# A change to a kernel

A Trainium2 kernel in raw Bass. Each change is traced through the code before it is run; then its result is given, and at the end why.

## The inputs

From the reference program:

~~~python
D_MODEL = 1024
BATCH = 1
SEQ = 512
DEPTH = 1
CHUNK = 64
EPS = 1e-6
NEG = -1e30
SWA_HEADS = 8
SWA_KV_HEADS = 2
SWA_HEAD_DIM = 64
SWA_WINDOW = 128
SWA_WINDOW_CHUNKS = SWA_WINDOW // CHUNK
MLA_HEADS = 8
MLA_Q_RANK = 256
MLA_KV_RANK = 128
MLA_NOPE_DIM = 64
MLA_ROPE_DIM = 32
MLA_V_DIM = 64
MLA_Q_BLOCK = 128
ROPE_THETA = 10000.0
SWA_Q_COLS = SWA_HEADS * SWA_HEAD_DIM
SWA_KV_COLS = SWA_KV_HEADS * SWA_HEAD_DIM
IN_COLS = SWA_Q_COLS + 2 * SWA_KV_COLS + MLA_Q_RANK + MLA_KV_RANK + MLA_ROPE_DIM
D_MIX = SWA_HEADS * SWA_HEAD_DIM + MLA_HEADS * MLA_V_DIM
PEER_HEADS = 8
PEER_N_KEYS = 128
PEER_N_EXPERTS = PEER_N_KEYS * PEER_N_KEYS
PEER_KEY_DIM = 128
PEER_TOPK = 16
PEER_TOKEN_BLOCK = 128
kernel_name = "hybrid_swa_mla_peer_adaln_block"
_drawn_inputs = setup_inputs
def setup_inputs(seed: int = 0) -> dict:
    key = jax.random.key(seed)
    ks = jax.random.split(key, 24)
    f32 = jnp.float32
    L = DEPTH
    def nrm(k, shape, scale):
        return jax.random.normal(k, shape, f32) * scale
    def gain(k, shape):
        return 1.0 + 0.05 * jax.random.normal(k, shape, f32)
    x = jax.random.normal(ks[0], (BATCH, SEQ, D_MODEL), f32)
    c = jax.random.normal(ks[1], (BATCH, D_MODEL), f32)
    positions = (jnp.arange(SEQ, dtype=jnp.int32)[None, :]
                 + jax.random.randint(ks[2], (BATCH, 1), 0, 1024, dtype=jnp.int32))
    return {
        'x': x,
        'c': c,
        'positions': positions,
        'w_ada': nrm(ks[3], (L, D_MODEL, 6 * D_MODEL), 0.5 * D_MODEL ** -0.5),
        'b_ada': nrm(ks[4], (L, 6 * D_MODEL), 0.02),
        'norm1_g': gain(ks[5], (L, D_MODEL)),
        'norm2_g': gain(ks[6], (L, D_MODEL)),
        'w_in': nrm(ks[7], (L, D_MODEL, IN_COLS), D_MODEL ** -0.5),
        'swa_q_norm': gain(ks[8], (L, SWA_HEAD_DIM)),
        'swa_k_norm': gain(ks[9], (L, SWA_HEAD_DIM)),
        'swa_sinks': nrm(ks[10], (L, SWA_HEADS), 1.0),
        'mla_q_a_norm': gain(ks[11], (L, MLA_Q_RANK)),
        'mla_kv_a_norm': gain(ks[12], (L, MLA_KV_RANK)),
        'mla_w_uq': nrm(ks[13], (L, MLA_Q_RANK, MLA_HEADS * (MLA_NOPE_DIM + MLA_ROPE_DIM)), MLA_Q_RANK ** -0.5),
        'mla_w_ukv': nrm(ks[14], (L, MLA_KV_RANK, MLA_HEADS * (MLA_NOPE_DIM + MLA_V_DIM)), MLA_KV_RANK ** -0.5),
        'mla_q_norm': gain(ks[15], (L, MLA_NOPE_DIM + MLA_ROPE_DIM)),
        'mla_k_norm': gain(ks[16], (L, MLA_NOPE_DIM + MLA_ROPE_DIM)),
        'w_out': nrm(ks[17], (L, D_MIX, D_MODEL), D_MIX ** -0.5),
        'peer_w_query': nrm(ks[18], (L, D_MODEL, PEER_HEADS * PEER_KEY_DIM), D_MODEL ** -0.5),
        'peer_sub_keys': nrm(ks[19], (L, PEER_HEADS, 2, PEER_N_KEYS, PEER_KEY_DIM // 2), (PEER_KEY_DIM // 2) ** -0.5),
        'peer_u': nrm(ks[20], (L, PEER_N_EXPERTS, D_MODEL), D_MODEL ** -0.5),
        'peer_v': nrm(ks[21], (L, PEER_N_EXPERTS, D_MODEL), PEER_HEADS ** -0.5),
    }
def setup_inputs(seed=0):
    import zlib
    import numpy as np
    out = dict(_drawn_inputs(seed))
    spreads = {}
    factors = {'norm1_g': 4.591,
     'swa_q_norm': 6.842,
     'swa_k_norm': 7.026,
     'mla_q_a_norm': 8.0,
     'mla_kv_a_norm': 4.289,
     'mla_q_norm': 8.0,
     'mla_k_norm': 8.0,
     'norm2_g': 5.47}
    for name, (base, spread) in spreads.items():
        noise = np.random.default_rng([zlib.crc32(name.encode()), seed]).standard_normal(out[name].shape)
        drawn = base * np.exp(spread * noise) if base else spread * noise
        out[name] = __import__('jax').numpy.asarray(drawn.astype(out[name].dtype))
    for name, factor in factors.items():
        out[name] = (out[name] * factor).astype(out[name].dtype)
    return out
~~~

## The kernel

This version passes the check below. Parts that the changes do not touch are left out, as marked.

~~~python
import concourse.bass as bass
from concourse import mybir
from concourse.alu_op_type import AluOpType as ALU
from contextlib import ExitStack
F32 = mybir.dt.float32
F32R = mybir.dt.float32r
I32 = mybir.dt.int32
U32 = mybir.dt.uint32
ACT = mybir.ActivationFunctionType
X = mybir.AxisListType.X
P = 128
D = 1024
T = 512
KD = D // P
TT = T // P
EPS = 1e-6
NEG = -1e30
SH, SKV, SD = 8, 2, 64
SG = SH // SKV
MH, NOPE, ROPE, VD = 8, 64, 32, 64
QK = NOPE + ROPE
# ... lines 22 to 29 left out
PH, NK, KTOP, PD = 8, 128, 16, 64
NT = NK
HB = 4
# ... lines 33 to 35 left out
ND = TT - 1
XT = 32
XR = P // XT
# ... lines 39 to 46 stand in the diff
ROUND = 12582912.0
def slope(h):
    return 2.0 ** (-8.0 * (h + 1) / SH)
def build(nc, xT, c, positions, position_cols, w_ada, b_ada, norm1_g, norm2_g, w_in, swa_q_norm, swa_k_norm,
# ... lines 51 to 53 left out
    with ctx:
        def sem(name):
            return ctx.enter_context(nc.semaphore(name))
        BASE = 16512
        END = 229344
        def region(start, entries):
            out, at = [], start
            for name, shape, dt in entries:
                size = 4
                for s in shape[1:]:
                    size *= s
                out.append(nc.alloc_sbuf_tensor_at(name, shape, dt, offset=at))
                at += (size + 31) // 32 * 32
            assert at <= END, (name, at - END)
            return out, at
        (res, ident, ones, iota, cT, b_cols, ada, g1, g2, gs, eps), at0 = region(BASE, [
            ("res", [P, KD, T], F32),
# ... lines 71 to 74 left out
        (hT,), at2 = region(at1, [("hT", [P, KD, T], F32)])
        (oT,), _ = region(at1, [("oT", [P, KD, T], F32)])
        (m_late,), _ = region(at0, [("m_late", [P, 2, 2 * MH, QK], F32)])
        (wlo0, whi0, wlo2), _ = region(at0, [("wlo0", [P, KD, CH], F32R), ("whi0", [P, KD, CH], F32R), ("wlo2", [P, KD, CH], F32R)])
        (oTlo,), _ = region(at1, [("oTlo", [P, KD, T], F32R)])
        (z, qkc, wuq, wukv, kvm, m2, distm, pb, qkT, g_swa, g_cq, g_ckv, g_mla, trig, posq,
         posqf, ss, rz, mss, mrz, nm, sm, rsm, sinks, freq, ropet), _ = region(at2, [
# ... lines 82 to 84 left out
            ("distm", [P, TT, 256], F32), ("pb", [P, 4, 2, PW], F32), ("qkT", [P, 2 * MH, T], F32),
# ... lines 86 to 101 left out
        posk_i = kvm_flat[:, 0:T].bitcast(I32)
        posk = kvm_flat[:, T:2 * T]
        ang = kvm_flat[:, 1024:1024 + TT * 32].rearrange("p (t s f) -> p t s f", t=TT, s=2)
        turns = kvm_flat[:, 1280:1280 + TT * 32].rearrange("p (t s f) -> p t s f", t=TT, s=2)
        spare = [qkT[:].rearrange("p a t -> p (a t)")[:, 4096:8192].rearrange("p (k n) -> p k n", k=KD),
                 qkc[:].rearrange("p a g t -> p (a g t)").rearrange("p (k n) -> p k n", k=KD)]
        rstd1 = pb[:].rearrange("p a j k -> p (a j k)")[:, 0:T]
# ... lines 109 to 115 stand in the diff
        (whi1,), _ = region(at_h, [("whi1", [P, KD, CH], F32R)])
        (oThi,), _ = region(at2, [("oThi", [P, KD, T], F32R)])
# ... lines 118 to 132 stand in the diff
        at_c = max(at_t, at_a)
        at4 = at_c
        raw, at4 = region(at4, [(f"raw{b}", [P, D], F32) for b in range(3)])
        hi, at4 = region(at4, [(f"hi{b}", [P, D], F32R) for b in range(3)])
# ... lines 137 to 146 stand in the diff
        act_in, at5 = region(at5, [(f"act_in{b}", [P, TD], F32) for b in range(4)])
        cf, at5 = region(at5, [(f"cf{b}", [P, TD], F32) for b in range(2)])
        chi, at5 = region(at5, [(f"chi{b}", [P, TD], F32R) for b in range(4)])
        clo, at5 = region(at5, [(f"clo{b}", [P, TD], F32R) for b in range(4)])
        (y_tok,), at5 = region(at5, [("y_tok", [P, D], F32)])
        assert at5 <= at_t - 2 * SLOTS * 4 - 4 * (3 * SU + 2 * XT)
        ps = ctx.enter_context(nc.psum_tensor("ps", [P, 8, 512], F32))
# ... lines 154 to 159 stand in the diff
        c_in = sem("c_in")
        small_in = sem("small_in")
        up_in = sem("up_in")
# ... lines 163 to 212 left out
        x1_ready = sem("x1_ready")
# ... lines 214 to 218 left out
        h2_hi = sem("h2_hi")
        h2_split = sem("h2_split")
        sk_in = sem("sk_in")
        qp_ps = sem("qp_ps")
# ... lines 223 to 226 left out
        ijw_ready = sem("ijw_ready")
# ... lines 228 to 231 left out
        oh_used = sem("oh_used")
        g_sb = sem("g_sb")
        g_out = sem("g_out")
        s_copied = sem("s_copied")
        s_out = [sem(f"s_out{b}") for b in range(2)]
        s_in = sem("s_in")
        s_free = sem("s_free")
        eq_ready = sem("eq_ready")
# ... lines 240 to 245 stand in the diff
        spread_ready = sem("spread_ready")
        row_in = [sem(f"row_in{b}") for b in range(NROWS)]
        row_used = sem("row_used")
# ... lines 249 to 265 left out
        dve_step = sem("dve_step")
        act_step = sem("act_step")
        pool_step = sem("pool_step")
        weights_of = {"ada": w_ada, "in": w_in, "out": w_out, "query": peer_w_query}
# ... lines 270 to 295 left out
        def p_view(u, kind):
            if kind == "s":
                return pb[:, u % 4, :, :]
            return pb[:, u % 4, :, :].rearrange("p j k -> p (j k)")[:, 0:512].unsqueeze(1)
# ... lines 300 to 303 left out
        parts = {("out", 0): (whi0, wlo2), ("out", 1): (whi1, wlo0), ("query", 0): (whi0, wlo2), ("query", 1): (whi1, wlo0)}
# ... lines 305 to 307 left out
        build_at = {p: S0 + (p - 1) * (SEARCH + BUILD) + SEARCH for p in range(1, TT)}
        search_at = {p: build_at[p] - SEARCH for p in range(1, TT)}
        search_at[0] = 0
# ... lines 311 to 321 stand in the diff
        row_step = row_step[:SLOTS] + [tail_at + 2 + j // 3 for j in range(SU - SLOTS)] + \
            [more_at + 1 + j // 3 for j in range(EARLY)] + [NT + n for n in sums_at]
        assert len(row_step) == 2 * SU
        x_tok = ps[:, 4:6, :].rearrange("p a c -> p (a c)")
        v_rows = v_tiles.rearrange("n p d -> (n p) d")
        def group(p, i, half):
# ... lines 328 to 338 stand in the diff
            def load_chunk(n):
                at, before = slot[n]
                if before:
                    sp.wait_ge(chunk_used[at], before)
                _, w, j, cols = chunks[n]
                sp.dma_start(chunk(n)[:, :, 0:cols],
                             w[:, j * CH:j * CH + cols].rearrange("(k p) n -> p k n", p=P)).then_inc(chunk_in[at], 16)
            sp.dma_start(cT[:], c).then_inc(c_in, 16)
            sp.dma_start(res[:], xT).then_inc(x_in, 16)
# ... lines 348 to 351 left out
            sp.wait_ge(mt_ps, 4 * TT)
            load_chunk(place["out", 1])
            sp.wait_ge(o_sb, NU)
            for n in range(place["ada", 6], place["ada", 10]):
                load_chunk(n)
            sp.wait_ge(mix_ps, KD)
            sp.dma_start(skT[:], sub_keys).then_inc(sk_in, 16)
            def load_tile(m):
                if 3 <= m < NT + 3:
                    sp.wait_ge(u_lo, m - 2)
                elif m >= NT + 3:
                    sp.wait_ge(v_lo, m - NT - 2)
                src = u_tiles[m] if m < NT else v_tiles[m - NT]
                sp.dma_start(raw[m % 3][:], src).then_inc(t_in[m % 3], 16)
            load_chunk(place["ada", 10])
            for m in range(2):
# ... lines 368 to 373 stand in the diff
            def send_gates(p, part):
                sp.wait_ge(g_sb, p * 2 * BUILD + 2)
                part_ = slice(part * (NT // GP), (part + 1) * (NT // GP))
                sp.dma_start(gates[p - 1, :, part_, :], stage[:, part_, :]).then_inc(g_out, 16)
            def load_weights(n):
                if n >= 4:
                    sp.wait_ge(c_mul, n - 3)
                if n % GB == 0:
                    b = n // GB
                    sp.dma_start(gate[b % 2][:], gates[:, :, n:n + GB, :].rearrange("a p i t -> p a i t")).then_inc(gate_in[b % 2], 16)
                sp.wait_ge(a_out[n % 2], 16 * (n // 2 + 2))
                sp.dma_start(act_in[n % 4][:], gelus[n]).then_inc(act_back[n % 4], 16)
# ... lines 386 to 392 stand in the diff
                for p in range(2, TT):
                    if 0 <= m - 4 - search_at[p] < GP:
                        send_gates(p - 1, m - 4 - search_at[p])
                if m == build_at[TT - 1] + 6:
                    sp.wait_ge(more_ready, 1)
                    sp.dma_start(more[0], Ef[P - XT:P, :]).then_inc(more_out, 16)
                    sp.dma_start(more[1], IJW[P - XT:P, 2, :, :].rearrange("p h k -> p (h k)")).then_inc(more_out, 16)
                if m == build_at[TT - 1] + 8:
                    sp.wait_ge(more_out, 32)
                    sp.dma_start(E2[:].bitcast(F32), more[0].rearrange("t (r k) -> (t r) k", r=XR)).then_inc(more_in, 16)
                    sp.dma_start(wg[:, SLOTS:SU], more[1].rearrange("t (r k) -> (t r) k", r=XR)).then_inc(more_in, 16)
                if m == tail_at + 4:
                    sp.wait_ge(oh_used, NGROUPS + 2)
                    sp.wait_ge(g_out, 16 * GP * (ND - 1))
                    for n in range(4):
                        load_weights(n)
            for n in range(NT):
                if n + 2 < NT:
# ... lines 411 to 416 stand in the diff
            sp.wait_ge(out_done, 16 * KD)
        @block.gpsimd
        def _(pool):
            nc.gpsimd.memset(eps[:], EPS)
            nc.gpsimd.memset(ones[:], 1.0).then_inc(const, 1)
            nc.gpsimd.iota(iota[:], pattern=[[1, P]], base=0, channel_multiplier=0,
# ... lines 423 to 425 left out
            nc.gpsimd.affine_select(out=ident[:], in_=ident[:], compare_op=ALU.not_equal, fill=1.0, base=0,
                                    pattern=[[-1, P]], channel_multiplier=1).then_inc(const, 1)
            def sum_squares(out, squares, ready, done, count):
                for k in range(1, count):
# ... lines 430 to 432 left out
                    nc.gpsimd.tensor_tensor(out, squares[:, 0, :] if k == 1 else out, squares[:, k, :], ALU.add).then_inc(done, 1)
            sum_squares(rstd1, hT, sq1, sq1_sum, KD)
            for tt in range(TT):
# ... lines 436 to 439 left out
                nc.gpsimd.tensor_copy(mk[:, :, NOPE:QK],
                                      z[:, tt, Z_KR:Z_KR + ROPE].unsqueeze(1).to_broadcast([P, MH, ROPE])).then_inc(m_built, 1)
            sum_squares(rstd2[:], h2T, sq2, sq2_sum, KD - 1)
            def low_u(m):
                pool.wait_ge(t_hi, m + 1)
                nc.gpsimd.tensor_tensor(lo[m % 3][:], raw[m % 3][:], hi[m % 3][:].bitcast(F32), ALU.subtract).then_inc(u_lo, 1)
            def gather(g):
# ... lines 447 to 452 stand in the diff
                    pool.wait_ge(more_in, 32)
                table, slot_ = (u_rows, g) if g < SU else (v_rows, g - SU)
                at = E[:, slot_:slot_ + 1] if slot_ < SLOTS else E2[:, slot_ - SLOTS:slot_ - SLOTS + 1]
                nc.gpsimd.indirect_dma_start(rows[g % NROWS], None, table,
                                             bass.IndirectOffsetOnAxis(ap=at, axis=0)).then_inc(row_in[g % NROWS], 16)
            g = 0
            for m in range(NT):
                low_u(m)
                while g < 2 * SU and (row_step[g - NROWS] <= m - 3 if g >= NROWS else m >= S0 + 2):
                    gather(g)
                    g += 1
            while g < 2 * SU:
# ... lines 465 to 467 left out
        def _(act):
            steps = [0]
            def settled(ins):
                steps[0] += 1
                ins.then_inc(act_step, 1)
                act.wait_ge(act_step, steps[0])
# ... lines 474 to 490 left out
            for k in range(KD):
                nc.scalar.activation(hT[:, k, :], res[:, k, :], ACT.Square).then_inc(sq1, 1)
            act.wait_ge(const, 1)
            act.wait_ge(ms1, 1)
            nc.scalar.activation(rstd1, ps[:, 6, :], ACT.Sqrt, bias=eps[:], scale=1.0 / D).then_inc(sd1, 1)
            for k in range(KD):
                act.wait_ge(h_scaled, k + 1)
                nc.scalar.activation(hT[:, k, :], hT[:, k, :], ACT.Identity, bias=ada[:, k:k + 1]).then_inc(h_ready, 1)
# ... lines 499 to 589 left out
            def exponentials(u):
                kind, b, _, _ = units[u]
# ... lines 592 to 603 left out
            def copy_pt(u):
                kind, b, _, _ = units[u]
# ... lines 606 to 636 left out
            for k in range(KD):
                act.wait_ge(x1_ready, k + 1)
                nc.scalar.activation(h2T[:, k, :], res[:, k, :], ACT.Square).then_inc(sq2, 1)
                if k == 4:
                    high_w(("query", 0))
            act.wait_ge(ms2, 1)
# ... lines 643 to 649 stand in the diff
            for h in range(PH):
                act.wait_ge(qp_ps, h + 1)
                nc.scalar.activation(qpT[:, h, :], ps[:, h % 4, :], ACT.Copy).then_inc(qp_sb, 1)
# ... lines 653 to 661 left out
            act.wait_ge(h2_split, KD)
            for p in range(TT):
# ... lines 664 to 667 left out
                for f in range(4):
                    last = nc.scalar.activation(to[:, 4 * f:4 * f + 4, :],
                                                ps[:, 4 * (1 - p % 2) + f, :].rearrange("p (a n) -> p a n", n=NK), ACT.Copy)
# ... lines 671 to 676 left out
            def gelu(n):
                act.wait_ge(a_ps, n + 1)
                act.wait_ge(a_out[n % 2], 16 * (n // 2 + 1))
                nc.scalar.activation(act_out[n % 2][:], ps[:, DOT_BANKS[n % 2], 0:TD], ACT.Gelu).then_inc(gelu_done, 1)
                act.wait_ge(gelu_done, n + 3)
                act.dma_start(gelus[n], act_out[n % 2][:]).then_inc(a_out[n % 2], 16)
            def weigh_one_hot(p, i, half):
                q = group(p, i, half)
                if q == group(p, 0, 0):
                    act.wait_ge(w_ready, p)
                act.wait_ge(eq_ready, q + 1)
                for t in range(HB):
                    col = (2 * i + half) * HB + t
                    last = nc.scalar.activation(ohW[half][:, t, :], eqI[:, half, t, :], ACT.Copy, scale=wS[:, col:col + 1])
                last.then_inc(ohw_ready, 1)
            def copy_gates(p, i, half):
                q, col = group(p, i, half), (2 * i + half) * HB
                act.wait_ge(oh_used, q + 3)
                nc.scalar.activation(stage[:, :, col:col + HB],
                                     ps[:, 2 + half, :].rearrange("p (t i) -> p i t", t=HB), ACT.Copy).then_inc(g_sb, 1)
            def weights(p):
                act.wait_ge(best_ready, p + 1)
                nc.scalar.activation(eW[:], eW[:], ACT.Exp).then_inc(best_exp, 1)
# ... lines 700 to 704 left out
            high(2)
            for n in range(NT):
                if n >= 1:
# ... lines 708 to 724 stand in the diff
                    nc.scalar.activation(cc[:], aa[:], ACT.Gelu).then_inc(aa_gelu, 1)
                if n >= NT - 3:
                    high_c(n - (NT - 3))
# ... lines 728 to 733 left out
        def _(pe):
# ... lines 735 to 756 left out
            pe.sem_inc(oh_used, 2)
# ... lines 758 to 843 left out
            def scores(u):
# ... lines 845 to 850 left out
                if kind == "s":
                    rows = slice(sub * SD, (sub + 1) * SD)
# ... lines 853 to 860 left out
            def transposes(u):
                kind, b, _, _ = units[u]
# ... lines 863 to 869 left out
            def values(u):
# ... lines 871 to 875 left out
                for slot, j, _, kb in pt_slots(kind, b):
                    half = j if kind == "s" else sub % 2
# ... lines 878 to 895 left out
            def product(out, key, at, hi_of, lo_of):
                whi, wlo = parts[key]
                for k in range(KD):
                    nc.tensor.matmul(out, whi[:, k, at:at + P], hi_of(k), start=(k == 0), stop=False)
                    nc.tensor.matmul(out, whi[:, k, at:at + P], lo_of(k), start=False, stop=False)
                    last = nc.tensor.matmul(out, wlo[:, k, at:at + P], hi_of(k), start=False, stop=(k == KD - 1))
                return last
            def product4(key, hi_of, lo_of, hi_ready, lo_ready, w_count, done):
                whi, wlo = parts[key]
                for k in range(KD):
                    pe.wait_ge(hi_ready, k + 1)
                    for j in range(4):
                        nc.tensor.matmul(ps[:, j, :], whi[:, k, j * P:(j + 1) * P], hi_of(k), start=(k == 0), stop=False)
                    pe.wait_ge(lo_ready, k + 1)
                    for j in range(4):
                        nc.tensor.matmul(ps[:, j, :], whi[:, k, j * P:(j + 1) * P], lo_of(k), start=False, stop=False)
                pe.wait_ge(w_split, w_count)
                for j in range(4):
                    for k in range(KD):
                        last = nc.tensor.matmul(ps[:, j, :], wlo[:, k, j * P:(j + 1) * P], hi_of(k), start=False, stop=(k == KD - 1))
                    last.then_inc(done, 1)
            pe.wait_ge(w_hi, 1)
            product4(("out", 0), lambda k: oThi[:, k, :], lambda k: oTlo[:, k, :], o_hi, o_split, 1, mix_ps)
            pe.wait_ge(mix_ps, 4)
            pe.sem_inc(chunk_used[slot[place["out", 0]][0]], 1)
            for m in range(4, KD):
                if m == 4:
                    pe.wait_ge(w_split, 2)
                pe.wait_ge(x1_ready, m - 3)
                product(ps[:, m % 4, :], ("out", 1), (m % 4) * P, lambda k: oThi[:, k, :], lambda k: oTlo[:, k, :]).then_inc(mix_ps, 1)
# ... lines 926 to 928 left out
            pe.sem_inc(chunk_used[slot[place["out", 1]][0]], 1)
            pe.wait_ge(sq2_sum, KD - 2)
            nc.tensor.matmul(ps[:, 5, :], ones[:], rstd2[:], start=True, stop=False)
# ... lines 932 to 938 stand in the diff
            for h in range(4, PH):
# ... lines 940 to 946 stand in the diff
            pe.sem_inc(chunk_used[slot[place["query", 1]][0]], 1)
            pe.wait_ge(sk_in, 16)
            def key_scores(tt):
                for h in range(PH):
                    if tt == 0:
                        pe.wait_ge(qp_sb, h + 1)
                    for half in range(2):
                        rows_ = slice(PD * half, PD * (half + 1))
                        last = nc.tensor.matmul(ps[:, 4 * (1 - tt % 2) + 2 * half + h // 4, (h % 4) * P:(h % 4 + 1) * P],
# ... lines 956 to 964 left out
            def turn_tokens(part, done):
# ... lines 966 to 968 left out
                else:
                    pe.wait_ge(row_used, SLOTS)
# ... lines 971 to 984 left out
            def token_gates(p, i, half):
# ... lines 986 to 992 left out
                last.then_inc(oh_used, 1)
            def turn_slots(p):
                pe.wait_ge(ijw_ready, p)
# ... lines 996 to 1012 left out
            def mix(n):
# ... lines 1014 to 1018 left out
                for d in (1, 2, 3, 6, 7, 4, 5, 0) if n == 0 else range(KD):
                    if n == 0 and d == 7:
                        pe.wait_ge(gelu_done, NT + 1)
                    if n == 0 and d == 4:
                        pe.wait_ge(row_used, SU)
# ... lines 1024 to 1035 left out
            for d in range(KD):
# ... lines 1037 to 1043 left out
                if d == 0:
                    pe.wait_ge(row_used, 2 * SU)
                    pe.wait_ge(spread_ready, 1)
                nc.tensor.transpose(ps[:, d, ND * P:T], y_tok[:, cols], ident[:])
                nc.tensor.matmul(ps[:, d, TD:ND * P], y_more[:, cols], spread[:], start=True, stop=True).then_inc(y_ps, 1)
        @block.vector
        def _(dve):
            steps = [0]
            def settled(ins):
                steps[0] += 1
                ins.then_inc(dve_step, 1)
                dve.wait_ge(dve_step, steps[0])
            tt_ = nc.vector.tensor_tensor
# ... lines 1057 to 1132 left out
            nc.vector.tensor_scalar(rz[:, :, SH:10], ss[:, :, SH:10], 1.0 / SD, EPS, ALU.mult, ALU.add).then_inc(z_var, 1)
# ... lines 1134 to 1144 left out
            def sum_queries(tt):
                dve.wait_ge(zq_stat, tt + 1)
                nc.vector.tensor_reduce(ss[:, tt, 0:SH], zsq_q.rearrange("p (h d) -> p h d", d=SD), X, ALU.add).then_inc(zq_summed, 1)
                dve.wait_ge(zq_summed, tt + 1)
                nc.vector.tensor_scalar(rz[:, tt, 0:SH], ss[:, tt, 0:SH], 1.0 / SD, EPS, ALU.mult, ALU.add).then_inc(z_var, 1)
            dve.wait_ge(trig_ready, 1)
            def rope(tt):
# ... lines 1152 to 1155 left out
                x1, x2 = m[:, :, NOPE:NOPE + 16], m[:, :, NOPE + 16:QK]
# ... lines 1157 to 1164 left out
                tt_(x2, t2, t0, ALU.add).then_inc(m_roped, 1)
            def sum_heads(tt):
                dve.wait_ge(m_sq, tt + 1)
                settled(nc.vector.tensor_reduce(mss[:], msq, X, ALU.add))
                nc.vector.tensor_scalar(mrz[:], mss[:], 1.0 / QK, EPS, ALU.mult, ALU.add).then_inc(m_var, 1)
            def norm_heads(tt):
# ... lines 1171 to 1174 left out
                tt_(m[:, 0:MH, :], m[:, 0:MH, :], g_mla[:, 0, :].unsqueeze(1).to_broadcast([P, MH, QK]), ALU.mult).then_inc(m_ready, 1)
            def norm_queries(tt):
# ... lines 1177 to 1179 left out
                tt_(zh, zh, rz[:, tt, 0:SH].unsqueeze(2).to_broadcast([P, SH, SD]), ALU.mult).then_inc(zqn_ready, 1)
# ... lines 1181 to 1200 left out
            def bias_and_max(u):
# ... lines 1202 to 1206 left out
                if kind == "s":
# ... lines 1208 to 1214 left out
                    nc.vector.tensor_reduce(nm[:, u % 4, :], pb[:, u % 4, :, k0:257], X, ALU.max, negate=True).then_inc(biased, 1)
                else:
                    settled(nc.vector.memset(ps[0:64, u % 3, b * P + 64:(b + 1) * P], NEG))
                    nc.vector.tensor_reduce(nm[:, u % 4, 0:1], ps[:, u % 3, 0:nk], X, ALU.max, negate=True).then_inc(biased, 1)
            def scale_probs(u):
                kind, b, _, _ = units[u]
# ... lines 1221 to 1228 left out
            def copy_out(u):
# ... lines 1230 to 1232 left out
                if kind == "s":
                    ins = nc.vector.tensor_copy(oT[:, 2 * sub + j0 // 2, cols], ps[:, 3 * (u % 2) + 3, 0:P])
                else:
                    rows = slice(64 * (sub % 2), 64 * (sub % 2) + 64)
                    ins = nc.vector.tensor_copy(oT[rows, 4 + sub // 2, cols], ps[rows, 3 * (u % 2) + 3, 0:P])
                ins.then_inc(o_sb, 1)
# ... lines 1239 to 1251 left out
            def low_w(key, count):
                dve.wait_ge(w_hi, count)
                whi, wlo = parts[key]
                tt_(wlo[:], chunk(place[key]), whi[:].bitcast(F32), ALU.subtract).then_inc(w_split, 1)
            for k in range(KD):
                dve.wait_ge(o_hi, k + 1)
                tt_(oTlo[:, k, :], oT[:, k, :], oThi[:, k, :].bitcast(F32), ALU.subtract).then_inc(o_split, 1)
# ... lines 1259 to 1261 left out
            for m in range(KD):
                dve.wait_ge(mix_ps, m + 1)
                nc.vector.scalar_tensor_tensor(out=res[:, m, :], in0=ps[:, m % 4, :], scalar=ada[:, 2 * KD + m:2 * KD + m + 1],
                                               in1=res[:, m, :], op0=ALU.mult, op1=ALU.add).then_inc(x1_ready, 1)
                if m == 4:
                    modulate(7)
                if m == 5:
                    low_w(("query", 0), 3)
            modulation(3, 10)
# ... lines 1271 to 1279 stand in the diff
                if k:
                    low_h2(k - 1)
            low_h2(KD - 1)
            low_w(("query", 1), 4)
            modulate(10)
# ... lines 1285 to 1308 stand in the diff
                dve.wait_ge(row_in[g % NROWS], 16 * (g // NROWS + 1))
# ... lines 1310 to 1343 stand in the diff
                q, col = group(p, i, half), (2 * i + half) * HB
                dve.wait_ge(oh_used, q + 1)
                each = iota[:].unsqueeze(1).to_broadcast([P, HB, P])
                tt_(eqI[:, half, :, :], each, ps[:, 6, col:col + HB].unsqueeze(2).to_broadcast([P, HB, P]), ALU.is_equal)\
# ... lines 1348 to 1356 stand in the diff
            settled(expert_numbers())
            nc.vector.tensor_copy(E[:], Ef[:]).then_inc(e_ready, 1)
            settled(nc.vector.memset(aa[:], 0.0))
            nc.vector.tensor_reduce(spread[:], ident[:].rearrange("p (t r) -> p t r", r=XR), X, ALU.add).then_inc(spread_ready, 1)
            g = 0
            def fill(count):
                nonlocal g
                for _ in range(min(count, SLOTS - g)):
# ... lines 1365 to 1371 stand in the diff
                dve.wait_ge(ijw_ps, p)
                nc.vector.tensor_copy(wS[:], ps[:, 6, 2 * P:3 * P]).then_inc(w_ready, 1)
# ... lines 1374 to 1380 stand in the diff
                dve.wait_ge(gate_in[b % 2], 16 * (b // 2 + 1))
                dve.wait_ge(act_back[n % 4], 16 * (n // 4 + 1))
                if n == 0:
                    dve.wait_ge(g_sb, NGROUPS + 2)
                if n >= 2:
                    dve.wait_ge(c_lo, n - 1)
                c, a = cf[n % 2], act_in[n % 4]
                sent = (ND - 1) * P
                tt_(c[:, 0:sent].rearrange("p (a t) -> p a t", t=P), a[:, 0:sent].rearrange("p (a t) -> p a t", t=P),
                    gate[b % 2][:, :, r, :], ALU.mult)
                tt_(c[:, sent:TD], a[:, sent:TD], stage[:, n, 0:TD - sent], ALU.mult).then_inc(c_mul, 1)
            def low_c(n):
                dve.wait_ge(c_hi, n + 1)
                tt_(clo[n % 4][:], cf[n % 2][:], chi[n % 4][:].bitcast(F32), ALU.subtract).then_inc(c_lo, 1)
            def low_v(n):
                m = NT + n
                dve.wait_ge(t_hi, m + 1)
                tt_(lo[m % 3][:], raw[m % 3][:], hi[m % 3][:].bitcast(F32), ALU.subtract).then_inc(v_lo, 1)
            def row_sum(n):
                g = SU + n
                dve.wait_ge(row_in[g % NROWS], 16 * (g // NROWS + 1))
# ... lines 1402 to 1404 left out
                row, y = rows[g % NROWS], y_tok if n < SLOTS else y_more
                if n in (0, SLOTS):
                    nc.vector.tensor_scalar(y[:], row, cc[:, n:n + 1], None, ALU.mult).then_inc(row_used, 1)
                else:
                    dve.wait_ge(row_used, g)
                    nc.vector.scalar_tensor_tensor(out=y[:], in0=row, scalar=cc[:, n:n + 1], in1=y[:],
                                                   op0=ALU.mult, op1=ALU.add).then_inc(row_used, 1)
            dve.wait_ge(oh_used, NGROUPS + 2)
            tt_(y_tok[:].rearrange("p (k t r) -> p k t r", k=KD, r=XR), gathered_more(h2hi).bitcast(F32), gathered_more(h2lo).bitcast(F32), ALU.add)\
                .then_inc(x_cols, 1)
            for g in range(SLOTS, SU):
                row_dot(g)
            dve.wait_ge(aa_gelu, 1)
            dve.wait_ge(more_in, 32)
            tt_(cc[:], cc[:], wg[:], ALU.mult).then_inc(cc_ready, 1)
            for n in range(EARLY):
                row_sum(n)
                if n >= EARLY - 3:
                    weigh(n - (EARLY - 3))
                    low_c(n - (EARLY - 3))
            low_v(0)
            low_v(1)
            for n in range(NT):
                if n + 3 < NT:
                    weigh(n + 3)
                if n + 2 < NT:
                    low_v(n + 2)
                for j, at in enumerate(sums_at):
                    if at == n:
# ... lines 1434 to 1439 stand in the diff
                                               in1=res[:, d, :], op0=ALU.mult, op1=ALU.add).then_inc(y_sb, 1)
def kernel(**inputs):
    import numpy as np
# ... lines 1443 to 1445 left out
    def cols(v):
        return np.ascontiguousarray(v.reshape(-1, P).T)
    sent = {
        "xT": np.ascontiguousarray(a["x"][0].T.reshape(KD, P, T).transpose(1, 0, 2)),
# ... lines 1450 to 1460 left out
        "sub_keys": a["peer_sub_keys"][0].transpose(1, 3, 0, 2).reshape(P, PH, NK),
        "u_tiles": a["peer_u"][0].reshape(NT, P, KD, P).transpose(0, 3, 2, 1).reshape(NT, P, D),
# ... lines 1463 to 1473 left out
~~~

## The check

Each version is built for the chip and then run in the instruction-level simulator with its race detector on. The run must end, and the outputs must be finite and agree with the reference within bounds. A version can fail by a data race, a semaphore race, a deadlock, NaN or inf, wrong values, a read of memory that it has not written, or a refusal by the build. The simulator fills memory that was never written with NaN and refuses most reads of bytes that still belong to an earlier tile.

## Change 1, to the kernel above

~~~diff
--- before.py
+++ after.py
@@ -39,8 +39,9 @@
 TD = ND * P - XT
 SLOTS = PH * KTOP
 SU = SLOTS + SLOTS // XR
-S0, SEARCH, BUILD, GP, GB = 12, 18, P // (2 * HB), 16, 4
-NROWS = 5
+S0, SEARCH, BUILD, GP, GB = 11, 17, P // (2 * HB), 16, 4
+NROWS = 7
+NC = KTOP // 2 * (KTOP + 1)
 MASKED = 1e33
 PW = 260
 PI2_A, PI2_B, PI2_C = 6.28125, 0.0019350051879882812, 3.019916050e-07
@@ -109,7 +110,7 @@
         (stage,), at_c = region(at0, [("stage", [P, NT, P], F32)])
         assert at_c == at2
         (qpT,), _ = region(at1, [("qpT", [P, PH, T], F32)])
-        (h2hi, h2lo), at3 = region(at2, [("h2hi", [P, T // XT, KD, XT], F32R), ("h2lo", [P, T // XT, KD, XT], F32R)])
+        (h2hi, h2lo), at3 = region(at2, [("h2hi", [P, KD, T], F32R), ("h2lo", [P, KD, T], F32R)])
         (y_more,), _ = region(at2, [("y_more", [P, D], F32)])
         (h2T,), at_h = region(at3, [("h2T", [P, KD, T], F32)])
         (skT, rstd2), at_h = region(at_h, [("skT", [P, PH, NK], F32), ("rstd2", [P, T], F32)])
@@ -118,15 +119,16 @@
         (sout0, sout1), at_h = region(at_h, [("sout0", [P, 2 * PH, NK], F32), ("sout1", [P, 2 * PH, NK], F32)])
         sout = (sout0, sout1)
         (accs_late,), at_a = region(at_h, [("accs_late", [P, 2, CH], F32)])
-        (s, sv, six, sixf, cand, best, bi, bia, abf, IJW, eW, eS, eR, eqI), at_t = region(at3, [
-            ("s", [P, 2 * PH, NK], F32), ("sv", [P, PH, 2, KTOP], F32), ("six", [P, PH, 2, KTOP], U32),
-            ("sixf", [P, PH, 2, KTOP], F32), ("cand", [P, PH, KTOP, KTOP], F32),
-            ("best", [P, PH, KTOP], F32), ("bi", [P, PH, KTOP], U32), ("bia", [P, 2, PH, KTOP], U32),
-            ("abf", [P, 2, PH, KTOP], F32), ("IJW", [P, 3, PH, KTOP], F32),
-            ("eW", [P, PH, KTOP], F32), ("eS", [P, PH], F32), ("eR", [P, PH], F32), ("eqI", [P, 2, HB, P], F32)])
-        eq = cand[:]
+        (s, sv, six, sixf, best, bi, bia, abf, IJW, eW, eS, eR), at_t = region(at3, [
+            ("s", [P, 2 * PH, NK], F32), ("sv", [P, 2, PH, KTOP], F32), ("six", [P, 2, PH, KTOP], U32),
+            ("sixf", [P, 2, PH, KTOP], F32), ("best", [P, PH, KTOP], F32), ("bi", [P, PH, KTOP], U32),
+            ("bia", [P, 2, PH, KTOP], U32), ("abf", [P, 2, PH, KTOP], F32), ("IJW", [P, 3, PH, KTOP], F32),
+            ("eW", [P, PH, KTOP], F32), ("eS", [P, PH], F32), ("eR", [P, PH], F32)])
+        (eq,), at_q = region(at_t, [("eq", [P, 2, PH, KTOP, KTOP], F32)])
+        (cand, eqI), at_t = region(at_t, [("cand", [P, PH, NC], F32), ("eqI", [P, 2, HB, P], F32)])
         ohJ, at_t = region(at_t, [(f"ohJ{b}", [P, HB, P], F32) for b in range(2)])
         ohW, at_t = region(at_t, [(f"ohW{b}", [P, HB, P], F32) for b in range(2)])
+        assert at_q <= at_t
         (wS, E, Ef, E2, wg, aa, cc, spread), at_t = region(at_t, [
             ("wS", [P, P], F32), ("E", [P, SLOTS], U32), ("Ef", [P, SLOTS], F32), ("E2", [P, SU - SLOTS], U32),
             ("wg", [P, SU], F32), ("aa", [P, SU], F32), ("cc", [P, SU], F32), ("spread", [P, XT], F32)])
@@ -137,10 +139,9 @@
         lo, at4 = region(at4, [(f"lo{b}", [P, D], F32R) for b in range(3)])
         act_out, at4 = region(at4, [(f"act_out{b}", [P, TD], F32) for b in range(2)])
         rows, at4 = region(at4, [(f"rows{b}", [P, D], F32) for b in range(3)])
-        (row_hi,), _ = region(at2 + ND * KD * P * 4, [("row_hi", [P, D], F32)])
-        (row_lo,), _ = region(at2 + (TT + ND) * KD * P * 4, [("row_lo", [P, D], F32)])
+        row_res, _ = region(BASE, [(f"row_res{b}", [P, D], F32) for b in range(4)])
         x_part = rows[0]
-        rows = [t[:] for t in rows + [row_hi, row_lo]]
+        rows = [t[:] for t in rows + row_res]
         (late,), at_l = region(END - KD * CH * 4, [("late", [P, KD, CH], F32)])
         spare.append(late[:])
         gate, at5 = region(at3, [(f"gate{b}", [P, ND - 1, GB, P], F32) for b in range(2)])
@@ -154,6 +155,7 @@
         ada_ps = ps[:, 7, 0:6 * KD]
         gates = nc.dram_tensor("gates", (ND - 1, P, NT, P), F32).ap()
         gelus = nc.dram_tensor("gelus", (NT, P, TD), F32).ap()
+        x1 = nc.dram_tensor("x1", (P, KD, T), F32).ap()
         more = nc.dram_tensor("more", (2, XT, SLOTS), F32).ap()
         keys = nc.dram_tensor("keys", (TT, P, 2 * PH * NK), F32).ap()
         x_in = sem("x_in")
@@ -240,6 +242,8 @@
         x_cols = sem("x_cols")
         x_tok_ready = sem("x_tok_ready")
         e_ready = sem("e_ready")
+        x1_out = sem("x1_out")
+        x1_in = sem("x1_in")
         more_ready = sem("more_ready")
         more_out = sem("more_out")
         more_in = sem("more_in")
@@ -311,11 +315,11 @@
         steps_of = {p: BUILD if p < TT - 1 else BUILD - XT // (2 * HB) for p in range(1, TT)}
         tail_at = build_at[TT - 1] + steps_of[TT - 1]
         building = {build_at[p] + i: (p, i) for p in range(1, TT) for i in range(steps_of[p])}
-        FILL, PER_BUILD, EARLY, MORE = (1, 1, 2, 2), (2, 3), 12, 6
+        FILL, PER_BUILD, EARLY, MORE = 15, 2, 4, 4
         row_step = []
         for p in range(1, TT):
-            row_step += [search_at[p] + 3 * (j + 1) for j in range(sum(FILL))]
-            row_step += [build_at[p] + i for i in range(steps_of[p]) for _ in range(PER_BUILD[i % 2])]
+            row_step += [search_at[p] + 1 + j for j in range(FILL)]
+            row_step += [build_at[p] + i for i in range(steps_of[p]) for _ in range(PER_BUILD)]
         assert len(row_step) >= SLOTS
         sums_at = [n for n in range(NT) for _ in range(2 if n % MORE == MORE - 1 else 1)][:SU - EARLY]
         more_at = tail_at + 3 + (SU - SLOTS) // 3
@@ -328,11 +332,11 @@
             return (p - 1) * 2 * BUILD + 2 * i + half
         NGROUPS = 2 * sum(steps_of.values())
         def dense(of, k):
-            return of[:, 0:TD // XT, k, :]
+            return of[:, k, 0:TD]
         def gathered(of):
-            return of[:, ND * P // XT:T // XT, :, :]
+            return of[:, :, ND * P:T]
         def gathered_more(of):
-            return of[:, TD // XT, :, :].unsqueeze(3).to_broadcast([P, KD, XT, XR])
+            return of[:, :, TD:ND * P].unsqueeze(3).to_broadcast([P, KD, XT, XR])
         block = ctx.enter_context(nc.Block())
         @block.sync
         def _(sp):
@@ -368,6 +372,8 @@
                 load_tile(m)
             load_chunk(place["ada", 11])
             load_tile(2)
+            sp.wait_ge(x1_ready, KD)
+            sp.dma_start(x1, res[:]).then_inc(x1_out, 16)
             for p in range(1, TT):
                 sp.wait_ge(s_copied, p + 1)
                 sp.dma_start(keys[p], sout[p % 2][:].rearrange("p a n -> p (a n)")).then_inc(s_out[p % 2], 16)
@@ -386,7 +392,7 @@
             for m in range(3, NT + 2):
                 load_tile(m)
                 for p in range(1, TT):
-                    if m == search_at[p - 1] + 12:
+                    if m == search_at[p - 1] + 10:
                         sp.wait_ge(s_free, p)
                         sp.wait_ge(s_out[p % 2], 16 * ((p + 1) // 2))
                         sp.dma_start(s[:].rearrange("p a n -> p (a n)"), keys[p]).then_inc(s_in, 16)
@@ -411,6 +417,8 @@
                     load_tile(NT + n + 2)
                 if n + 4 < NT:
                     load_weights(n + 4)
+            sp.wait_ge(row_used, 2 * SU)
+            sp.dma_start(res[:], x1).then_inc(x1_in, 16)
             for d in range(KD):
                 sp.wait_ge(y_sb, d + 1)
                 sp.dma_start(outT[d], res[:, d, :]).then_inc(out_done, 16)
@@ -447,6 +455,7 @@
                 if g == 0:
                     pool.wait_ge(e_ready, 1)
                     pool.wait_ge(x_tok_ready, 1)
+                    pool.wait_ge(x1_out, 16)
                 if g >= NROWS:
                     pool.wait_ge(row_used, g - NROWS + 1)
                 if g == SLOTS:
@@ -643,7 +652,7 @@
             nc.scalar.activation(rstd2[:], ps[:, 5, :], ACT.Sqrt, bias=eps[:], scale=1.0 / D).then_inc(sd2, 1)
             for k in range(KD):
                 act.wait_ge(h2_scaled, k + 1)
-                nc.scalar.activation(h2hi[:, :, k, :], h2T[:, k, :].rearrange("p (t c) -> p t c", c=XT), ACT.Identity,
+                nc.scalar.activation(h2hi[:, k, :], h2T[:, k, :], ACT.Identity,
                                      bias=ada[:, 3 * KD + k:3 * KD + k + 1])\
                     .then_inc(h2_hi, 1)
             high_w(("query", 1))
@@ -708,17 +717,17 @@
                     high(n + 2)
                 if n in building:
                     p, i = building[n]
-                    if i == 0 and p >= 2:
-                        act.wait_ge(g_out, 16 * GP * (p - 1))
                     for half in range(2):
                         weigh_one_hot(p, i, half)
                     gelu(n)
+                    if i == 0 and p >= 2:
+                        act.wait_ge(g_out, 16 * GP * (p - 1))
                     for half in range(2):
                         copy_gates(p, i, half)
                     continue
                 gelu(n)
                 for p in range(TT):
-                    if n == search_at[p] + (10 if p == 0 else 14):
+                    if n == search_at[p] + (9 if p == 0 else 14):
                         weights(p)
                 if n == more_at:
                     act.wait_ge(row_used, SU)
@@ -932,7 +941,7 @@
             pe.wait_ge(sq2, KD)
             nc.tensor.matmul(ps[:, 5, :], ones[:], h2T[:, KD - 1, :], start=False, stop=True).then_inc(ms2, 1)
             pe.wait_ge(w_hi, 3)
-            product4(("query", 0), lambda k: h2hi[:, :, k, :], lambda k: h2lo[:, :, k, :], h2_hi, h2_split, 3, qp_ps)
+            product4(("query", 0), lambda k: h2hi[:, k, :], lambda k: h2lo[:, k, :], h2_hi, h2_split, 3, qp_ps)
             modulation(10)
             pe.wait_ge(qp_ps, 4)
             pe.sem_inc(chunk_used[slot[place["query", 0]][0]], 1)
@@ -940,7 +949,7 @@
                 if h == 4:
                     pe.wait_ge(w_split, 4)
                 pe.wait_ge(qp_sb, h - 3)
-                product(ps[:, h % 4, :], ("query", 1), (h % 4) * P, lambda k: h2hi[:, :, k, :], lambda k: h2lo[:, :, k, :]).then_inc(qp_ps, 1)
+                product(ps[:, h % 4, :], ("query", 1), (h % 4) * P, lambda k: h2hi[:, k, :], lambda k: h2lo[:, k, :]).then_inc(qp_ps, 1)
                 if h == 6:
                     modulation(11)
             pe.wait_ge(qp_ps, PH)
@@ -1271,9 +1280,9 @@
             reverse(rstd2[:], sd2)
             def low_h2(k):
                 dve.wait_ge(h2_hi, k + 1)
-                nc.vector.scalar_tensor_tensor(out=h2lo[:, :, k, :], in0=h2T[:, k, :].rearrange("p (t c) -> p t c", c=XT),
+                nc.vector.scalar_tensor_tensor(out=h2lo[:, k, :], in0=h2T[:, k, :],
                                                scalar=ada[:, 3 * KD + k:3 * KD + k + 1],
-                                               in1=h2hi[:, :, k, :].bitcast(F32), op0=ALU.add, op1=ALU.subtract).then_inc(h2_split, 1)
+                                               in1=h2hi[:, k, :].bitcast(F32), op0=ALU.add, op1=ALU.subtract).then_inc(h2_split, 1)
             for k in range(KD):
                 nc.vector.scalar_tensor_tensor(out=h2T[:, k, :], in0=res[:, k, :], scalar=gs[:, k:k + 1], in1=rstd2[:],
                                                op0=ALU.mult, op1=ALU.mult).then_inc(h2_scaled, 1)
@@ -1285,24 +1294,27 @@
             modulate(11)
             modulation(5, 12)
             dve.sem_inc(ada_read, 1)
-            def top16(vals, idx, lists, n, between, fills):
+            def top16(vals, idx, lists, n, pause):
+                def settled_after_pause(ins):
+                    steps[0] += 1
+                    ins.then_inc(dve_step, 1)
+                    pause()
+                    dve.wait_ge(dve_step, steps[0])
                 for a in range(n):
                     last = nc.vector.max(vals(a)[:, 0:8], lists(a))
-                settled(last)
+                settled_after_pause(last)
                 for a in range(n):
                     last = nc.vector.max_index(idx(a)[:, 0:8], vals(a)[:, 0:8], lists(a))
-                settled(last)
-                between(fills[0])
+                settled_after_pause(last)
                 for a in range(n):
                     last = nc.vector.match_replace(lists(a), vals(a)[:, 0:8], lists(a), -3.0e38)
-                settled(last)
+                settled_after_pause(last)
                 for a in range(n):
                     last = nc.vector.max(vals(a)[:, 8:16], lists(a))
-                settled(last)
-                between(fills[1])
+                settled_after_pause(last)
                 for a in range(n):
                     last = nc.vector.max_index(idx(a)[:, 8:16], vals(a)[:, 8:16], lists(a))
-                settled(last)
+                settled_after_pause(last)
             def row_dot(g):
                 if g == SLOTS:
                     dve.wait_ge(x_tok_ready, 2)
@@ -1310,34 +1322,50 @@
                 row = rows[g % NROWS]
                 nc.vector.scalar_tensor_tensor(out=row, in0=row, scalar=1.0, in1=x_tok, op0=ALU.mult, op1=ALU.mult,
                                                accum_out=aa[:, g:g + 1]).then_inc(row_used, 1)
-            def search(p, between):
+            def search(p, pause):
                 if p == 0:
                     dve.wait_ge(s_copied, 1)
                 else:
                     dve.wait_ge(s_in, p * 16)
-                top16(lambda a: sv[:, a % PH, a // PH, :], lambda a: six[:, a % PH, a // PH, :], lambda a: s[:, a, :], 2 * PH, between, FILL[0:2])
+                top16(lambda a: sv[:, a // PH, a % PH, :], lambda a: six[:, a // PH, a % PH, :], lambda a: s[:, a, :], 2 * PH, pause)
                 dve.sem_inc(s_free, 1)
                 if p == 0:
                     dve.wait_ge(key_ps, TT)
                     dve.wait_ge(s_out[0], 16)
                     dve.wait_ge(s_out[1], 32)
+                if p >= 2:
+                    dve.wait_ge(oh_used, group(p - 1, steps_of[p - 1], 0) + 2)
                 nc.vector.tensor_copy(sixf[:], six[:])
-                settled(tt_(cand[:], sv[:, :, 0, :].unsqueeze(3).to_broadcast([P, PH, KTOP, KTOP]),
-                           sv[:, :, 1, :].unsqueeze(2).to_broadcast([P, PH, KTOP, KTOP]), ALU.add))
-                top16(lambda a: best[:, a, :], lambda a: bi[:, a, :],
-                      lambda a: cand[:, a, :, :].rearrange("p i j -> p (i j)"), PH, between, FILL[2:4])
+                half = KTOP // 2
+                first, second = sv[:, 0, :, :], sv[:, 1, :, :]
+                tt_(cand[:, :, 0:half * KTOP].rearrange("p h (i j) -> p h i j", j=KTOP),
+                    first[:, :, 0:half].unsqueeze(3).to_broadcast([P, PH, half, KTOP]),
+                    second.unsqueeze(2).to_broadcast([P, PH, half, KTOP]), ALU.add)
+                settled(tt_(cand[:, :, half * KTOP:NC], first[:, :, half:KTOP], second[:, :, 0:1].to_broadcast([P, PH, half]), ALU.add))
+                top16(lambda a: best[:, a, :], lambda a: bi[:, a, :], lambda a: cand[:, a, :], PH, pause)
                 tt_(eW[:], best[:], best[:, :, 0:1].to_broadcast([P, PH, KTOP]), ALU.subtract).then_inc(best_ready, 1)
                 nc.vector.tensor_scalar(bia[:, 0, :, :], bi[:], 4, None, ALU.logical_shift_right)
                 settled(nc.vector.tensor_scalar(bia[:, 1, :, :], bi[:], 15, None, ALU.bitwise_and))
                 settled(nc.vector.tensor_copy(abf[:], bia[:]))
-                for half in range(2):
-                    settled(tt_(eq, abf[:, half, :, :].unsqueeze(3).to_broadcast([P, PH, KTOP, KTOP]),
-                               iota[:, 0:KTOP].unsqueeze(1).unsqueeze(1).to_broadcast([P, PH, KTOP, KTOP]), ALU.is_equal))
-                    settled(tt_(eq, eq, sixf[:, :, half, :].unsqueeze(2).to_broadcast([P, PH, KTOP, KTOP]), ALU.mult))
-                    settled(nc.vector.tensor_reduce(IJW[:, half, :, :], eq, X, ALU.add))
+                pause()
+                settled(nc.vector.scalar_tensor_tensor(out=bia[:, 0, :, :].bitcast(F32), in0=abf[:, 0, :, :], scalar=float(half),
+                                                       in1=abf[:, 1, :, :], op0=ALU.is_ge, op1=ALU.mult))
+                tt_(abf[:, 0, :, :], abf[:, 0, :, :], bia[:, 0, :, :].bitcast(F32), ALU.add)
+                settled(tt_(abf[:, 1, :, :], abf[:, 1, :, :], bia[:, 0, :, :].bitcast(F32), ALU.subtract))
+                for j in range(KTOP):
+                    last = nc.vector.scalar_tensor_tensor(
+                        out=eq[:, :, :, :, j], in0=abf[:], scalar=float(j),
+                        in1=sixf[:, :, :, j].unsqueeze(3).to_broadcast([P, 2, PH, KTOP]),
+                        op0=ALU.is_equal, op1=ALU.mult)
+                    if j % 6 == 5:
+                        pause()
+                settled(last)
+                settled(nc.vector.tensor_reduce(IJW[:, 0:2, :, :], eq[:], X, ALU.add))
+                pause()
                 dve.wait_ge(best_exp, p + 1)
                 settled(nc.vector.tensor_reduce(eS[:], eW[:], X, ALU.add))
                 settled(nc.vector.reciprocal(eR[:], eS[:]))
+                pause()
                 out = wg[:, 0:SLOTS].rearrange("p (h k) -> p h k", h=PH) if p == 0 else IJW[:, 2, :, :]
                 return tt_(out, eW[:], eR[:].unsqueeze(2).to_broadcast([P, PH, KTOP]), ALU.mult)
             def one_hot(p, i, half):
@@ -1348,9 +1376,9 @@
                     .then_inc(eq_ready, 1)
                 tt_(ohJ[half][:], each, ps[:, 6, P + col:P + col + HB].unsqueeze(2).to_broadcast([P, HB, P]), ALU.is_equal)\
                     .then_inc(oh_ready, 1)
-            tt_(x_part[:].rearrange("p (k g c) -> p g k c", k=KD, c=XT), gathered(h2hi).bitcast(F32), gathered(h2lo).bitcast(F32), ALU.add)\
+            tt_(x_part[:].rearrange("p (k c) -> p k c", k=KD), gathered(h2hi).bitcast(F32), gathered(h2lo).bitcast(F32), ALU.add)\
                 .then_inc(x_cols, 1)
-            settled(search(0, lambda count: None))
+            settled(search(0, lambda: None))
             def expert_numbers():
                 return nc.vector.scalar_tensor_tensor(out=Ef[:].rearrange("p (h k) -> p h k", h=PH), in0=IJW[:, 0, :, :], scalar=float(NK),
                                                       in1=IJW[:, 1, :, :], op0=ALU.mult, op1=ALU.add)
@@ -1365,7 +1393,7 @@
                     row_dot(g)
                     g += 1
             for p in range(1, TT):
-                search(p, fill).then_inc(ijw_ready, 1)
+                search(p, lambda: fill(1)).then_inc(ijw_ready, 1)
                 if p == TT - 1:
                     settled(expert_numbers())
                     nc.vector.tensor_copy(Ef[:].bitcast(U32), Ef[:]).then_inc(more_ready, 1)
@@ -1374,7 +1402,7 @@
                 for i in range(steps_of[p]):
                     for half in range(2):
                         one_hot(p, i, half)
-                    fill(PER_BUILD[i % 2])
+                    fill(PER_BUILD)
             assert g == SLOTS
             def weigh(n):
                 b, r = n // GB, n % GB
@@ -1434,6 +1462,7 @@
                         row_sum(EARLY + j)
                 if n + 3 < NT:
                     low_c(n + 3)
+            dve.wait_ge(x1_in, 16)
             for d in range(KD):
                 dve.wait_ge(y_ps, NT - 3 + d + 1)
                 nc.vector.scalar_tensor_tensor(out=res[:, d, :], in0=ps[:, d, :], scalar=ada[:, 5 * KD + d:5 * KD + d + 1],
~~~

### Trace

1. The hunks, in order.
 - Constants: `S0, SEARCH` become 11, 17; `NROWS` becomes 7; new `NC` = 8·17 = 136.
 - `h2hi`/`h2lo` become `[P, KD, T]`.
 - `sv`, `six`, `sixf` swap axes; `eq` overlays `cand`, `eqI`, `ohJ`, `ohW`.
 - Row buffers 3..6 become `row_res` over `res`.
 - New DRAM tensor `x1`, new semaphores `x1_out` and `x1_in`.
 - `FILL` 15, `PER_BUILD` 2, `EARLY` 12→4, `MORE` 6→4, with a new `row_step`.
 - `dense`/`gathered`/`gathered_more` are re-indexed.
 - SP saves `res`, moves the key reload to +10 and restores `res` at the end.
 - `gather(0)` waits on `x1_out`.
 - ACT moves its `g_out` wait and calls `weights(0)` at step 9.
 - PE and DVE use the new operand layout.
 - `top16`/`search` use `pause`, 136 candidates and a new index decode; a wait on `oh_used` is added.
 - The final DVE loop waits on `x1_in`.

2. Does `row_res` clobber live `res`? `res` is the first entry at `BASE`, 8·512·4 = 16384 bytes, and four rows of 4096 bytes cover exactly that. SP waits `x1_ready` for KD before saving. Gather 0 waits `x1_out` 16 and `e_ready`; the latter follows DVE's `h2T` reads of `res`, and ACT's squares precede `ms2`. The restore waits `row_used` 2·SU, and DVE waits `x1_in` 16. DMA completion at the full 16 means landed data, as the Trainium skill's DMA page says. Closed.

3. Are 136 candidates enough? Rank (i, j) has at least (i+1)(j+1)−1 larger-or-equal sums. For i ≥ 8, j ≥ 1 that is at least 17, so it is never needed beyond 16. Decoding bi = 128+r gives high part 8, low part r; `is_ge` 8 times r gives r, hence 8+r and 0. For bi = 37: 2 and 5, correction 0. Each dependent read follows a `settled`. The values hold.

4. The `eq` overlay: `eq` is 2·8·16·16·4 = 16384 bytes. `cand` 4352 + `eqI` 4096 + two `ohJ` 4096 + two `ohW` 4096 = 16640, so `at_q <= at_t` holds. For p = 2 the added wait is group(1,16,0)+2 = 34, against `oh_used` starting at 2 plus 32 groups, so PE has finished every old one-hot. ACT's `eqI` reads precede those matmuls. Closed for p = 2; p = 3 gives 66, likewise.

5. Layout: `gathered` is tokens 384..511, `gathered_more` tokens 352..383, `dense` 0..351 (TD = 384−32). `x_part` as `(k c)` has the same token order as `(k g c)`. The views agree.

6. Schedule numbers. XR = 4, so SU = 128+32 = 160. `search_at` = 0, 11, 44, 77; `build_at` = 28, 61, 94; `steps_of` = 16, 16, 12. `tail_at` = 106, `more_at` = 106+3+10 = 119. Pauses per search: 5+5+1+2 (j = 5, 11)+1+1 = 15 = `FILL`. Rows: 47+47+39 = 133 ≥ 128. `sums_at` has 128+32 = 160 entries, cut to 156. Total 128+32+4+156 = 320 = 2·SU, so both asserts hold.

7. Can the pool stall in the middle of a search? In search 2, pause j uses row 47+j, scheduled at 45+j. The gather that reuses its buffer is at m = 48+j. `best_exp` needs ACT step 58; pause 14 comes after it, scheduled at 59, so the pool blocks on it no earlier than m = 62, after `low_u(62)`. ACT reaches 58 first. The wait for 34 falls after the fifth pause and needs PE only through the first build. No cycle.

8. The moved `g_out` wait: it still precedes `copy_gates`, the writer of `stage`. For p = 2, sends run at m = 48..63; ACT at step 61 has requested tile 63, whose loading needs `u_lo` 61. SP can reach it, so it closes.

9. The end of the u phase, with `EARLY` 4. `row_step[160..163]` = `more_at + 1 + j // 3` = 120, 120, 120, 121. The pool's condition is `row_step[g - NROWS] <= m - 3`, so at m = 123 it takes g = 167, 168, 169 (indices 160, 161, 162). `gather` waits `row_used >= g - NROWS + 1`: 161, 162, 163. Question: can DVE supply 163 while the pool stands at m = 123?

10. DVE gives 160 through the dots. ACT at 119 waits for 160 and issues the `aa_gelu` activation; gather 159 is due when `row_step[152]` = 106+2+8 = 116, at m = 119, and is reachable. DVE then runs `for n in range(EARLY)`: `row_sum(0)` gives 161. With `EARLY - 3` = 1, n = 1 runs `row_sum(1)` (162), then `weigh(0)`, then `low_c(0)`. `low_c(0)` has `dve.wait_ge(c_hi, n + 1)`, that is 1. `row_sum(2)`, the one that would make 163, is behind it on the same queue.

11. Who raises `c_hi`? ACT's `high_c(n - (NT - 3))` runs under `if n >= NT - 3`, first at n = 125, behind `high(127)` and `gelu(125)`. `high` needs tile 127; SP's `load_tile(127)` has `sp.wait_ge(u_lo, m - 2)` = 125. `u_lo` 125 comes from `low_u(124)`, on the pool behind gather 169. At m = 123 the pool has given only 124. The bodies of `high` and `high_c` are left out; the position of the call and SP's printed wait carry the argument.

12. The cycle: pool gather 169 waits for `row_sum(2)`; DVE `low_c(0)` waits for ACT step 125; ACT waits for tile 127; SP waits for `u_lo` 125; the pool must pass gather 169. With the old numbers, `more_at` = 123 puts the first such gathers at m = 127, after `low_u(127)`, and `low_c(0)` came only after ten row sums. There the ring was open; lowering the start, `EARLY` and the step positions closed it.

13. Remaining place: the final restore of `res` waits 2·SU = 320, never reached here. It adds no earlier fault.

14. Forecast: layouts, overlay and save/restore hold, and no earlier race is seen. The ring in step 12 uses only counts and queue order, so every schedule meets it near tile 123. The run is expected to hang.

Verdict before the run: it deadlocks (chance of passing: 5 in 100).

### Result

The version deadlocked.

~~~text
DeadlockException: Deadlock detected!
simulate(): machine quiescent with 6 timeline(s) still parked — deadlock:
  Core 0: ACT waits for PE, PE waits for PL, PL waits for DVE, DVE waits for ACT.
  Core 0: ACT is stuck at I-5024 (EventSemaphore, just before kernel.py:689): a_ps (Sem217) is 124 and must be >= 125. PE I-11170 (Matmult, kernel.py:992) would add 1, but comes 24 instructions after I-11146, where PE is stuck; 3 more instructions would add to it.
  Core 0: PE is stuck at I-11146 (EventSemaphore, just before kernel.py:990): u_lo (Sem215) is 124 and must be >= 125. PL I-2227 (TensorTensor, kernel.py:453) would add 1, but comes 2 instructions after I-2224, where PL is stuck; 3 more instructions would add to it.
  Core 0: PL is stuck at I-2224 (RegisterMove, just before kernel.py:465): row_used (Sem208) is 162 and must be >= 163. DVE I-17037 (TensorScalarPtr, kernel.py:1438) would add 1, but comes 2 instructions after I-17033, where DVE is stuck; 157 more instructions would add to it.
  Core 0: DVE is stuck at I-17033 (TensorTensor, kernel.py:1422): c_hi (Sem228) is 0 and must be >= 1. ACT I-5037 (Activation, kernel.py:713) would add 1, but comes 8 instructions after I-5024, where ACT is stuck; 127 more instructions would add to it.
  Core 0: SP is stuck at I-563 (DMACopy, kernel.py:369): u_lo (Sem215) is 124 and must be >= 125. PL I-2227 (TensorTensor, kernel.py:453) would add 1, but comes 2 instructions after I-2224, where PL is stuck; 3 more instructions would add to it.
~~~

## Trying a fix

Step 12's ring, met as step 10 foretold: `row_used` is 162 where the pool needs 163, `c_hi` 0 where DVE needs 1, `u_lo` and `a_ps` 124. The repair must put `row_sum(2)` and `row_sum(3)` ahead of `low_c(0)`, since gather 170 needs 164; `EARLY = 4` can then stay.

~~~diff
--- before.py
+++ after.py
@@ -1448,7 +1448,7 @@
             for n in range(EARLY):
                 row_sum(n)
-                if n >= EARLY - 3:
-                    weigh(n - (EARLY - 3))
-                    low_c(n - (EARLY - 3))
+            for n in range(3):
+                weigh(n)
+                low_c(n)
             low_v(0)
             low_v(1)
~~~

Row sums 0 to 3 use gathers 160 to 163, all due by m = 120 and none behind `c_hi`. They raise `row_used` to 164, which serves gathers 167 to 170, the last ones inside the tile loop; later gathers follow `low_u(127)`. The order of `weigh` and `low_c` among themselves is kept, and no space changes. The remaining risk is a race or a wrong value in the v phase or the restore of `res`, which the hang hid. Chance of passing: 85 in 100.

The patched version passed the check.

The run confirms the repair, though the patched version was not run on a chip. It cures the fault: `row_sum(2)` and `row_sum(3)` no longer stand behind `c_hi`. It keeps `EARLY = 4` and gives up `weigh` and `low_c` of 0 and 1 between row sums. "The repair must put" is too strict: scheduling gathers 169 and 170 after `low_u(127)` should open the ring as well (inferred, not run). "Step 12's ring" is not quite the reported one: ACT waits for PE in `gelu(124)`, not for tile 127. The hunks of change 1 passed together; no run tests one alone.

## Why change 1 failed

What decides the case is queue order against semaphore counts: an increment that stands on its own queue behind a wait which needs that same increment never comes. The rule comes from the code and the message.

Before the change `more_at` = 123 put the first gathers that wait for a row sum at m = 127, after `low_u(127)`, and ten row sums preceded `low_c(0)`.

A chip would hang too (not run): the Trainium skill's PSUM page calls the ScalarE, VectorE and GpSimd queues strict FIFO.

The trace in hindsight. The forecast was right. Steps 9 and 10 decided it. Step 12 is false in one link, "ACT waits for tile 127": ACT has not reached step 125, where tile 127 is needed, and is stuck in `gelu(124)` behind PE, which needs `u_lo` 125. SP is parked on `u_lo` 125 as step 11 says, but as a bystander of the reported ring. Step 11 rested in part on left-out bodies and named that. The pass of the patched version settles, for the simulator, the doubts about the `eq` overlay, the 136 candidates and the saving of `res`.

To carry over. When a change moves gathers, row sums or the waits between them, or changes the number of row buffers, list for each gather inside the tile loop the `row_used` it needs, and check that no wait ahead of that increment on DVE's queue needs, directly or through ACT, PE or SP, a `low_u` that stands behind the gather on the pool's queue.
